# Two-layer transformer trunk with window pooling, local attention and gated feed-forward

A Trainium2 kernel in Tile, and a series of changes to it. Each change is traced through the code, then its result is given.

Layer 0 mixes tokens by banded window sums and `pool_linear`, layer 1 by windowed attention with sinks, and each layer ends in `gate_up`, which builds its products from seven block products, and `down`. TensorE multiplies operands split into a rounded and a remainder part, ScalarE and VectorE evacuate PSUM and normalise, GpSimd helps with splits, and DMAs stream the weights. The norms are generators in `background`, advanced by `tick()` between matmul groups and finished by `drain`. Tiles take slots of tagged pools: `wp` gives `w8` four slots, `xlp` gives `xl` three, `rawp` gives `raw` two, and `pguA` gives `g` four slots of two banks. The framework derives every semaphore from the order in which the code issues reads and writes of a tile, and a slot is reused once the last access of its tile is done.

## The inputs

The reference program's inputs, by name, type and shape:

~~~text
x: float32 [1, 1024, 1024]
meta_tokens: float32 [16, 1024]
norm_mix_pre: float32 [2, 1024]
norm_mix_post: float32 [2, 1024]
norm_ffn_pre: float32 [2, 1024]
norm_ffn_post: float32 [2, 1024]
pool_w: float32 [1, 4, 256, 256]
pool_scale: float32 [1, 1024]
kv_norm: float32 [1024]
w_k: float32 [1024, 128]
b_k: float32 [128]
w_v: float32 [1024, 128]
b_v: float32 [128]
w_q: float32 [1, 1024, 1024]
b_q: float32 [1, 1024]
w_o: float32 [1, 1024, 1024]
b_o: float32 [1, 1024]
sinks: float32 [1, 16]
rel_bias: float32 [32, 16]
w_gate_up: float32 [2, 1024, 5632]
w_down: float32 [2, 2816, 1024]
~~~

## The kernel

This version passes the check below. Parts that the changes do not touch are left out, as marked.

~~~python
import math
from contextlib import ExitStack
import concourse.bass as bass
import concourse.tile as tile
from concourse import mybir
from concourse.masks import make_identity
from concourse._compat import with_exitstack
F32 = mybir.dt.float32
F32R = mybir.dt.float32r
AF = mybir.ActivationFunctionType
ALU = mybir.AluOpType
P = 128
D = 1024
NK = D // P
L = 1040
NMETA = 16
DFF = 2816
NF = DFF // P
NH = 16
EPS = 1e-6
NEG = -1.0e30
WINDOWS = (2, 4, 8, 16)
CA = ((0, 528, 264), (528, 512, 512))
CB = ((16, 512, 512), (528, 512, 512))
C3 = float(3.0 * 2.0 ** (-2.0 / 3.0))
LNA = float(math.log(2.0) / -3.0)
(V_PRE0, V_POST0, V_FPRE0, V_FPOST0, V_KV, V_PRE1, V_POST1, V_FPRE1, V_FPOST1,
 V_SCALE, V_BO, V_BQ) = (8 * i for i in range(12))
V_BK, V_BV, V_SINK, NV = 96, 97, 98, 114
EW = 368
E_FROM, E_TO = 112, 256
BW = 240
WARM = 38
BASES = (0, 240, 480, 720, 800)
SQ_BUFS = 3
TAIL_POOL = ((0, 2, 4, 6), (0, 2, 4, 6), (1, 4))
TAIL_SUMMED = (8, 0)
TAIL_LAG = (1, 5, 0)
TAIL_AHEAD = (0, 0, 1)
SQUARE_DVE = ((0, 1),)
LO_POOL = ((1, 1), (2, 1))
MBAND_ENG = 'vggg'
TAIL = (slice(0, 256), slice(256, 512))
Q_FIRST = (12, 12)
ON_DVE = ("S2", "A22")
AHEAD = 2
FILL = (0.6, 3.8, 0.4)
FILL_S = 2.0
NORM_ENG = 'vvvv'
FILL_0 = (2.0, 4.0)
@with_exitstack
def trunk(ctx, tc, x_tok, x_ch, w_gu, w_dn, w_qkv, w_o, w_pool, vecs, bias, band, mband, out):
    nc = tc.nc
    PSUM = bass.MemoryType.PSUM
    cnt = [0]
    def name(s):
        cnt[0] += 1
        return f"{s}_{cnt[0]}"
    def pool(nm, bufs, side="left", space=None):
        kw = {} if space is None else {"space": space}
        if space is None:
            kw["side"] = side
        return tc.tile_pool(name=nm, bufs=bufs, reuse_waits="tile", **kw)
    dram = ctx.enter_context(tc.tile_pool(name="dram", bufs=1, space=bass.MemoryType.DRAM))
# ... lines 65 to 73 left out
    for st in range(3):
        for c in range(2):
            xs[st, c] = dram.tile([P, NK, CA[c][1]], F32, name=f"xs{st}{c}")
    for layer, ch in enumerate((CA, CB)):
        for c in range(2):
            actd[layer, c] = dram.tile([P, NF, ch[c][1]], F32, name=f"act{layer}{c}")
        held_d[layer] = dram.tile([P, Q_FIRST[layer], 2, ch[0][1]], F32, name=f"held{layer}")
    vec = const.tile([P, NV], F32, name="vec")
    nc.sync.dma_start(vec, vecs)
    nvec = const.tile([P, NV], F32, name="nvec")
    nc.vector.tensor_scalar(nvec, vec, -1.0, None, op0=ALU.mult)
    ones = const.tile([P, P], F32, name="ones")
    nc.vector.memset(ones, 1.0 / D)
    ident = const.tile([P, P], F32, name="ident")
    make_identity(nc, ident)
    epsb = const.tile([P, 1], F32, name="epsb")
    nc.vector.memset(epsb, EPS)
    lnab = const.tile([P, 1], F32, name="lnab")
# ... lines 92 to 94 left out
    def step():
        try:
            passed.append(next(background[0]))
        except StopIteration:
            background.pop(0)
            passed.clear()
    def tick(k=1):
        for _ in range(k):
            if background:
                step()
    def drain(mark=None):
        while background and (mark is None or mark not in passed):
            step()
    def push(gen):
        background.append(gen)
        return gen
    def drain_to(gen):
        while any(g is gen for g in background):
            step()
    def lnexp_table(after):
        ld = nc.scalar.preload_act_table_set("natural_log_exp_and_others")
        if after is not None:
            tc.add_manual_dep(ld.ins, after.ins.name,
                              mybir.DependencyInfo(mybir.DependencyClass.NoSync, mybir.DependencyReason.DATA),
                              reason="table for the norm")
        return ld
    def banks_of(newbank, n, s):
        if n == 2 * s and newbank is cur["shared"] and "two" in cur:
            t = cur["two"]()
            return [(t[:, i, :s], slice(i * s, i * s + s)) for i in range(2)]
        return [(newbank()[:, :s], slice(i, i + s)) for i in range(0, n, s)]
    def mm3(ps, wh, wl, xh, xl, first, last):
        for a, b, st, sp in ((wh, xh, first, False), (wh, xl, False, False), (wl, xh, False, last)):
            for t, sl in ps:
                nc.tensor.matmul(t, a, b[:, sl], start=st, stop=sp)
    def split(hi, lo, src, eng=None):
        nc.scalar.copy(hi, src)
        (eng or nc.vector).tensor_tensor(lo, src, hi.bitcast(F32), op=ALU.subtract)
    def load_w(src, gain=None, pl=None, tag="w8", eng=None):
        w = (pl or wp).tile([P, 2, 1024], F32R, tag=tag, name=name("w8"))
        raw = rawp.tile([P, 1024], F32, tag="raw", name=name("raw"))
        nc.sync.dma_start(raw, src)
        if gain is not None:
            k = gain.shape[-1]
            v = raw.rearrange("p (k n) -> p k n", k=k)
            nc.gpsimd.tensor_tensor(v, v, gain.unsqueeze(2).to_broadcast([P, k, 1024 // k]), op=ALU.mult)
        split(w[:, 0], w[:, 1], raw, eng or nc.gpsimd)
        return w
    def rstd(msrc, n, h, dst, after):
        l = tmp.tile([P, n], F32, tag="sq", name=name("l"), bufs=SQ_BUFS)
# ... lines 145 to 152 left out
    def mean_bc(ps, src, first=True, last=True):
        for t, sl in ps:
            mi = nc.tensor.matmul(t, ones, src[:, sl], start=first, stop=last)
        return mi
    class Squares:
        def __init__(self, n, s, newbank, eng=None, summed=None):
            self.n, self.s, self.newbank, self.eng = n, s, newbank, eng
            self.summed = (NK if summed is None else summed) if eng is not None else 0
            self.acc = tmp.tile([P, n], F32, tag="acc", name=name("acc"))
            self.k, self.wait, self.ps = 0, [], None
        def add(self, src):
            if self.summed and self.k == 0:
                nc.scalar.activation(self.acc, src, AF.Square)
            else:
                q = tmp.tile([P, self.n], F32, tag="sq", name=name("sq"), bufs=SQ_BUFS)
                nc.scalar.activation(q, src, AF.Square)
                if self.k < self.summed:
                    self.eng.tensor_tensor(self.acc, self.acc, q, op=ALU.add)
                else:
                    self.wait.append((q, self.k))
                    if len(self.wait) > 2:
                        self.pop()
            self.k += 1
        def start(self):
            if self.ps is None:
                self.ps = banks_of(self.newbank, self.n, self.s)
                if self.summed:
                    self.mi = mean_bc(self.ps, self.acc, True, self.summed == NK)
        def pop(self):
            self.start()
            q, k = self.wait.pop(0)
            self.mi = mean_bc(self.ps, q, k == 0, k == NK - 1)
        def mean(self):
            self.start()
            while self.wait:
                self.pop()
            return self.ps, self.mi, self.acc
    def whole(hi, lo):
        return lambda m: (hi[:, m], lo[:, m])
    def halves(t0, t1):
        return lambda m: ((t0, t1)[m // 4][:, m % 4], (t0, t1)[m // 4][:, 4 + m % 4])
    def split_x(dst, m, src, gpre, hi_eng="a"):
        hi, lo = dst(m)
        if gpre is None:
# ... lines 197 to 201 left out
        else:
            g = vec[:, gpre + m:gpre + m + 1]
            if hi_eng == "v":
                nc.vector.tensor_scalar(hi, src, g, None, op0=ALU.mult)
            else:
                nc.scalar.activation(hi, src, AF.Copy, scale=g)
            nc.vector.scalar_tensor_tensor(out=lo, in0=src, scalar=g, in1=hi.bitcast(F32),
                                           op0=ALU.mult, op1=ALU.subtract)
    def follow(ins, prev):
        if prev is not None:
            tc.add_manual_dep(ins.ins, prev.ins.name,
                              mybir.DependencyInfo(mybir.DependencyClass.NoSync, mybir.DependencyReason.DATA),
                              reason="order of the blocks")
    def post_norm(sq, lag, y, cols, gpost, xsrc, xdst, pre_nr=None, nr_out=None, dst=None, gpre=None,
                  bank2=None, res=None, lag_r=3, lag2=6, on_pool=(), ahead=0, hi_eng="a", pace=1, comb=None, xls=None):
        n = cols.stop - cols.start
        for _ in range(lag):
            yield
        ps, mi, h = sq.mean()
        R = nrp.tile([P, n], F32, tag="R", name=name("R"))
        if pre_nr is None:
            rstd(ps, n, h, R, mi)
        else:
            pn = pre_nr[:, cols]
            for t, sl in ps:
                mi = nc.vector.tensor_tensor(R[:, sl], t, pn[:, sl], op=ALU.mult)
            mi = nc.vector.tensor_tensor(R, R, pn, op=ALU.mult)
            rstd([(R, slice(0, n))], n, h, R, mi)
            nc.vector.tensor_tensor(R, R, pn, op=ALU.mult)
        for _ in range(lag_r):
            yield
# ... lines 233 to 239 left out
        def finish(z):
# ... lines 241 to 245 left out
            else:
                ins = nc.vector.tensor_tensor(x, x, y[:, m, cols], op=op)
                follow(ins, prev)
            if dst is not None:
                split_x(dst, m, x, gpre, hi_eng)
            if nr_out is not None:
                sq2.add(x)
            if i:
                nc.sync.dma_start(xdst[:, sl[k], cols], xl[k])
                if comb is not None:
                    combine(k, xl[k], gpre, n, *comb)
            return prev if m in on_pool else ins
        for z in range(NK):
            k, i = divmod(z, 2)
            m = pairs[k][i]
            if i == 0:
                if xls is not None:
                    xl[k] = xls[:, k % 2]
                    nc.sync.dma_start(xl[k], xsrc[:, sl[k], cols])
                elif res is None:
                    xl[k] = xlp.tile([P, 2, n], F32, tag="xl", name=name("xl"))
                    nc.sync.dma_start(xl[k], xsrc[:, sl[k], cols])
                else:
                    xl[k] = res[:, sl[k], cols]
            ym = y[:, m, cols]
            ins = nc.vector.scalar_tensor_tensor(out=ym, in0=ym, scalar=vec[:, gpost + m:gpost + m + 1], in1=R,
                                                 op0=ALU.mult, op1=ALU.mult)
            follow(ins, prev)
            prev = ins
            late.append(z)
            if len(late) > ahead:
                prev = finish(late.pop(0))
            for _ in range(pace):
                yield
        while late:
# ... lines 281 to 288 left out
    def combine(k, x, gpre, n, X, x0):
        n0 = x0.shape[-1]
        g1 = xlp.tile([P, 2, n0], F32, tag="xl", name=name("g1"))
        g0 = xlp.tile([P, 2, n0], F32, tag="xl", name=name("g0"))
# ... lines 293 to 299 left out
        def out(w, src):
            split(X[w][:, k], X[w][:, 4 + k], src)
# ... lines 302 to 310 left out
    def load_x(dst, src, n, gpre, hi_eng="a"):
        for m in range(NK):
            if m % 2 == 0:
                xl = xlp.tile([P, 2, n], F32, tag="xl", name=name("xl"))
                nc.sync.dma_start(xl, src[:, m:m + 2])
            split_x(dst, m, xl[:, m % 2], gpre, hi_eng)
            yield
    def newbig(n, dt=F32R):
        return big.tile([P, NK, n], dt, tag="big", name=name("big"))
    def nr_tile(store, c, n):
        def f():
            store[c] = nrp.tile([P, n], F32, tag=f"nr{c}", name=name("nr"))
            return store[c]
        return f
    def gate_up(layer, chunks, X, nr, bank, extra):
        n0, n1, s = chunks[0][1], chunks[1][1], chunks[0][2]
        ns = n0 // s
        ad = [actd[layer, c] for c in range(2)]
        ring = [wp.tile([P, 2, 2, 512], F32R, tag="w8", name=name("ring")) for _ in range(3)]
        slots = [t[:, i] for t in ring for i in range(2)]
        def sv(t):
            return t[:, :n0].rearrange("p (a b) -> p a b", a=ns)
        def prod(b, w, x, first):
            for k in range(4):
                for z, (i, j) in enumerate(((0, 0), (0, 1), (1, 0))):
                    for a in range(ns):
                        nc.tensor.matmul(b[:, a, :s], w[:, i, k * P:k * P + P], X[x][:, 4 * j + k, a * s:a * s + s],
                                         start=first and k == 0 and z == 0, stop=k == 3 and z == 2,
                                         skip_group_check=not first)
                if k % 2:
                    tick()
        def raw_block(q, k2):
            raw = rawp.tile([P, 1024], F32, tag="raw", name=name("raw"))
            nc.sync.dma_start(raw, w_gu[layer, q, k2])
            return raw
        def gate0(src, t):
            nc.vector.tensor_tensor(sv(t), src, sv(nr[0]), op=ALU.mult)
            nc.scalar.activation(t, t, AF.Silu, scale=-1.0)
# ... lines 349 to 351 left out
        def fetch(q, k2):
            if q < NF:
                if q % 2 == 0:
                    held_raw[q, k2] = raw_block(q, k2)
                else:
                    held_raw[q, k2] = more[:, k2]
                    nc.sync.dma_start(more[:, k2], w_gu[layer, q, k2])
        def raws(q):
            Q = blocks[q]
            if Q.w is None:
                G, U = held_raw.pop((q, 0)), held_raw.pop((q, 1))
                s1, s2 = (tmp.tile([P, 512], F32, tag="sq", name=name(x), bufs=SQ_BUFS) for x in ("s1", "s2"))
# ... lines 364 to 382 left out
        count = [0]
        def run(jobs):
            ready = []
            for t, (_, _, job) in enumerate(jobs):
                while len(ready) < min(len(jobs), t + len(slots) - 1):
                    q, what, _ = jobs[len(ready)]
                    ready.append(operand(q, what))
                job(ready[t])
        def first(qs):
            jobs = []
            def p1(q):
                def job(w):
                    Q = blocks[q] = Block()
                    Q.b = bank()
                    prod(Q.b, w, "B11", True)
                    Q.s1 = tmp.tile([P, n0], F32, tag="tmp", name=name("s1"))
                    nc.scalar.copy(sv(Q.s1), Q.b[:, :, :s])
                    nc.sync.dma_start(held_d[layer][:, q, 0], Q.s1)
                return job
            def p2(q):
                def job(w):
                    Q = blocks[q]
                    prod(Q.b, w, "B21", False)
                    t0 = tmp.tile([P, n0], F32, tag="tmp", name=name("t0"))
                    nc.scalar.copy(sv(t0), Q.b[:, :, :s])
                    nc.sync.dma_start(held_d[layer][:, q, 1], t0)
                return job
            for q in range(qs + 2):
                if q < qs:
                    jobs.append((q, 0, p1(q)))
                if q > 1:
                    jobs.append((q - 2, 1, p2(q - 2)))
            pair = {}
            def weights(t):
                if t % 2 == 0:
                    pair[0] = rawp.tile([P, 2, 512], F32, tag="raw", name=name("raw"))
                    for i in range(2):
                        q, half, _ = jobs[t + i]
                        nc.sync.dma_start(pair[0][:, i], w_gu[layer, q, 0, :, 512 * half:512 * half + 512])
                return pair[0][:, t % 2]
            return [(q, lambda t=t: weights(t), job) for t, (q, half, job) in enumerate(jobs)]
        def steps(q):
            Q = blocks[q] = Block()
            Q.w, full = None, q >= Q_FIRST[layer]
            def held():
                Q.st = xlp.tile([P, 2, n0], F32, tag="xl", name=name("st"))
                Q.s1, Q.t0 = Q.st[:, 0], Q.st[:, 1]
                if not full:
                    nc.sync.dma_start(Q.st, held_d[layer][:, q])
            Q.held = held
            def p6(w):
                Q.u2 = tmp.tile([P, n0], F32, tag="acc", name=name("u2"))
                Q.u3 = tmp.tile([P, n0], F32, tag="tmp", name=name("u3"))
                Q.b2 = bank()
                prod(Q.b2, w, "T2", True)
                v(sv(Q.u2), Q.b2[:, :, :s], sv(Q.s1), op=ALU.add)
            def p1(w):
                held()
                Q.b1 = bank()
                prod(Q.b1, w, "B11", True)
                nc.scalar.copy(sv(Q.s1), Q.b1[:, :, :s])
            def p2(w):
                prod(Q.b1, w, "B21", False)
                gate0(Q.b1[:, :, :s], Q.t0)
            def p5(w):
                Q.b3 = bank()
                prod(Q.b3, w, "T1", True)
                v(sv(Q.u3), Q.b3[:, :, :s], sv(Q.u3), op=ALU.add)
            def p7(w):
                prod(Q.b2, w, "T3", False)
                v(sv(Q.u3), Q.b2[:, :, :s], sv(Q.s1), op=ALU.add)
                if not full:
                    gate0(sv(Q.t0), Q.t0)
            def p4(w):
                prod(Q.b2, w, "T4", False)
                v(sv(Q.s1), Q.b2[:, :, :s], sv(Q.s1), op=ALU.add)
                v(Q.s1, Q.s1, Q.t0, op=ALU.mult)
                nc.sync.dma_start(ad[0][:, q], Q.s1)
                if q + 2 < nfirst:
                    blocks[q + 2].held()
            def p3(w):
                prod(Q.b3, w, "B22", False)
                v(sv(Q.u2), Q.b3[:, :, :s], sv(Q.u2), op=ALU.add)
                t1, a1 = Q.u2[:, :n1], Q.u3[:, :n1]
                nc.gpsimd.tensor_tensor(t1, t1, nr[1], op=ALU.mult)
                nc.scalar.activation(t1, t1, AF.Silu, scale=-1.0)
                v(a1, a1, t1, op=ALU.mult)
                nc.sync.dma_start(ad[1][:, q], a1)
            of = {"P6": (q, "S2", p6), "P1": (q, "A11", p1), "P2": (q, "A12", p2), "P5": (q, "S1", p5),
                  "P7": (q, "S3", p7), "P4": (q, "A22", p4), "P3": (q, "S4", p3)}
            if not full:
                del of["P1"], of["P2"]
            return of
        nfirst = Q_FIRST[layer]
        run(first(nfirst))
        drain()
        ex = extra()
        slots[:] = [ex[:, 1024 * i:1024 * i + 1024].rearrange("p (a b) -> p a b", a=2) for i in range(4)] + slots
        more = wp.tile([P, 2, 1024], F32, tag="w8", name=name("more"))
        count[0] = 0
        for q in range(2):
            fetch(q, 0)
            fetch(q, 1)
        jobs, last = [], {}
        for q in range(NF + 1):
            now = steps(q) if q < NF else {}
            of = {**now, **{x + "'": last[x] for x in ("P4", "P3") if x in last}}
            order = "P1 P6 P4' P3' P7 P5 P2" if q == NF - 1 else "P1 P6 P4' P3' P2 P7 P5"
            jobs += [of[x] for x in order.split() if x in of]
            last = now
        for q in range(2):
            blocks[q].held()
        run(jobs)
    def down(layer, chunks, passes, newd, wd, a2, ar, done):
        z = [0]
        def wt():
            z[0] += 1
            return (wd if z[0] % 3 == 0 else wp).tile([P, 2, 1024], F32R, tag="w8", name=name("w8"))
        for c, cols, ms, late, latek in passes:
# ... lines 502 to 504 left out
            def mm(m, k):
                if m not in held:
                    held[m] = banks_of(newd, n, s)
                a, w = kept[k]
                o = (m - ms[0]) * P
                mm3(held[m], w[:, 0, o:o + P], w[:, 1, o:o + P], a[:, 0], a[:, 1], k == 0, k == NF - 1)
            for k in range(NF):
                nw = len(ms) * P
                w = wt()
                raw = rawp.tile([P, nw], F32, tag="raw", name=name("raw"))
                nc.sync.dma_start(raw, w_dn[layer, k * P:(k + 1) * P, ms[0] * P:ms[0] * P + nw])
                split(w[:, 0, :nw], w[:, 1, :nw], raw, nc.gpsimd)
                a = a2.tile([P, 2, n], F32R, tag="a2", name=name("a2"))
                at = ar.tile([P, n], F32, tag="ar", name=name("ar"))
# ... lines 519 to 525 left out
                if k >= latek - 1:
# ... lines 527 to 529 left out
                    tick()
            done(c, cols, ms, held)
    nr, nra, xg, xa, chain = {}, {}, {}, {}, {}
    cur = {}
    def newbank():
        return cur["bank"]()
    cur["shared"] = newbank
    y1p = pool("y1A", 1, "right")
    y1pool = y1p.__enter__()
    with pool("y0A", 1, "right") as y0pool, pool("wdA", 2, "right") as wd, pool("actA", 2) as actp, \
            pool("ppaA", 4, space=PSUM) as ppa, pool("ppdA", 4, space=PSUM) as ppd:
        def newa():
            return ppa.tile([P, 512], F32, tag="a", name=name("a"))
        def newd():
            return ppd.tile([P, 512], F32, tag="d", name=name("d"))
        cur["bank"] = newd
        lnexp_table(None)
        warm = newa()
        for i in range(WARM):
            nc.tensor.matmul(warm[:, :P], ones, ones, start=True, stop=True)
        E = actp.tile([P, 4, EW], F32R, tag="act", name="E")
        nb = 4 * (E_TO - E_FROM)
        first = y0pool.tile([P, nb + 2048], F32, tag="y", name="first")
# ... lines 553 to 555 left out
        E0 = xlp.tile([P, 4, BW], F32R, tag="xl", name="E0")
        nc.vector.memset(E0.bitcast(F32), 0.0)
        xta = y1pool.tile([P, 4, 1024], F32, tag="y", name="xta")
        M, xb, xt, ph, plo = [], {}, {}, {}, {}
        def token_load(i, h):
            k = 2 * i + h
            t0 = BASES[i] - NMETA + P * h
            xt[i, h] = raw = xta[:, k % 6] if k % 6 < 4 else xtb[:, k % 6 - 4]
            if t0 < 0:
                nc.vector.memset(raw[:NMETA], 0.0)
                nc.sync.dma_start(raw[NMETA:], x_tok[:P - NMETA, :])
            else:
                nc.sync.dma_start(raw, x_tok[t0:t0 + P, :])
        def token_block(i, h):
            xb[i, h] = (wd if i == 0 else wp).tile([P, 2, 1024], F32R, tag="w8", name=name("xr"))
            hi, lo = xb[i, h][:, 0], xb[i, h][:, 1]
            raw = xt[i, h]
            sc = const.tile([P, 4], F32, tag="sc", name=name("sc"), bufs=4)
            if (i, h) in SQUARE_DVE:
                nc.vector.tensor_tensor_reduce(out=hi, in0=raw, in1=raw, scale=1.0, scalar=0.0, op0=ALU.mult,
                                               op1=ALU.add, accum_out=sc[:, 0:1])
            else:
                nc.scalar.activation(hi, raw, AF.Square, accum_out=sc[:, 0:1])
            nc.vector.tensor_scalar(sc[:, 1:2], sc[:, 0:1], 1.0 / D, EPS, op0=ALU.mult, op1=ALU.add)
            nc.scalar.activation(sc[:, 2:3], sc[:, 1:2], AF.Ln)
            nc.scalar.activation(sc[:, 2:3], sc[:, 2:3], AF.Exp, bias=lnab, scale=-0.5)
            nc.vector.tensor_tensor(sc[:, 1:2], sc[:, 1:2], sc[:, 2:3], op=ALU.mult)
            nc.vector.tensor_tensor(sc[:, 1:2], sc[:, 1:2], sc[:, 2:3], op=ALU.mult)
            nc.vector.scalar_tensor_tensor(out=sc[:, 3:4], in0=sc[:, 1:2], scalar=-C3, in1=sc[:, 2:3],
                                           op0=ALU.add, op1=ALU.mult)
            if (i, h) in LO_POOL:
                nc.vector.tensor_scalar(raw, raw, sc[:, 3:4], None, op0=ALU.mult)
                split(hi, lo, raw, nc.gpsimd)
                return
            nc.vector.tensor_scalar(hi, raw, sc[:, 3:4], None, op0=ALU.mult)
            nc.vector.scalar_tensor_tensor(out=lo, in0=raw, scalar=sc[:, 3:4], in1=hi.bitcast(F32),
                                           op0=ALU.mult, op1=ALU.subtract)
        def band_window(i, ticks=False):
            o0, o1 = BASES[i], BASES[i] + BW
            if i == 4:
                o0 += BW - (o1 - BASES[i - 1] - BW)
            for cb in range(NK):
                g, cs = cb // 2, slice(cb * P, (cb + 1) * P)
                ps = newd()[:, :BW]
                terms = []
                for h in range(2):
                    e = E[:, g, P * (1 - h):P * (1 - h) + BW] if (i, h) != (0, 0) else E0[:, g]
                    terms += [(xb[i, h][:, 0, cs], e), (xb[i, h][:, 1, cs], e)]
                if i == 0:
                    x0 = xb[0, 0]
                    terms += [(x0[:32, 0, cs], M[g][:, 0]), (x0[:32, 1, cs], M[g][:, 0]), (x0[:32, 0, cs], M[g][:, 1])]
                for z, (a, b) in enumerate(terms):
                    nc.tensor.matmul(ps, a, b, start=z == 0, stop=z == len(terms) - 1)
                for c in range(2):
                    a, b = max(o0, CA[c][0]), min(o1, CA[c][0] + CA[c][1])
                    if a < b:
                        sl = slice(a - CA[c][0], b - CA[c][0])
                        split(ph[c][:, cb, sl], plo[c][:, cb, sl], ps[:, a - BASES[i]:b - BASES[i]])
                if ticks:
                    tick()
        def pool_linear(c, ph, plo, y, wps, sq):
            _, n, s = CA[c]
            for m in range(NK):
                g, nb = m // 2, m % 2
                ps = banks_of(newa, n, s)
                for kc in range(2):
                    o = ((g % 2) * 2 + kc) * 256 + nb * P
                    w = wps[g // 2]
                    mm3(ps, w[:, 0, o:o + P], w[:, 1, o:o + P], ph[:, 2 * g + kc], plo[:, 2 * g + kc],
                        kc == 0, kc == 1)
                for t, sl in ps:
                    nc.scalar.activation(y[:, m, sl], t, AF.Copy, scale=vec[:, V_SCALE + m:V_SCALE + m + 1])
                sq.add(y[:, m])
                tick()
        for h in range(2):
            token_load(0, h)
        nc.sync.dma_start(Ef, band)
        for q in range(2):
            mf = xlp.tile([32, 2, 2, BW], F32, tag="xl", name=name("mf"))
            nc.sync.dma_start(mf, mband[:, 2 * q:2 * q + 2])
            for g in range(2):
                mr = tmp.tile([32, 2, BW], F32R, tag=("tmp", "acc")[q], name=name("mr"))
# ... lines 638 to 640 left out
                else:
                    (nc.gpsimd if e == "g" else nc.vector).tensor_copy(mr, mf[:, g])
                M.append(mr)
        for i in (1, 2):
            for h in range(2):
# ... lines 646 to 655 left out
        band_window(0)
        wps.append(load_w(w_pool[:, 1024:], vec[:, V_PRE0 + 4:V_PRE0 + 8], wd))
        band_window(1)
        for i in (3, 4):
# ... lines 660 to 663 left out
            for h in range(2):
                token_block(i, h)
        y0 = y0pool.tile([P, NK, 528], F32, tag="y", name="yp0")
        sq = Squares(528, 264, newa, nc.gpsimd)
        pool_linear(0, ph[0], plo[0], y0, wps, sq)
        X = {"B11": newbig(528), "B21": newbig(528)}
        chain[0] = push(post_norm(sq, 4, y0, slice(0, 528), V_POST0, x_ch[:, :, 0:528], xs[0, 0], None,
                                  nr_tile(nr, 0, 528), halves(X["B11"], X["B21"]), V_FPRE0, bank2=newbank, lag_r=5,
                                  lag2=12, hi_eng="v"))
        band_window(3, True)
        band_window(4, True)
        y1 = y1pool.tile([P, NK, 512], F32, tag="y", name="yp1")
        sq = Squares(512, 512, newbank, nc.gpsimd)
        pool_linear(1, ph[1], plo[1], y1, wps, sq)
        drain("x")
    sqa, kvw, w_ahead, ya_ffn = {}, {}, [], {}
    with pool("x2A", 1, "right") as p2, pool("x1A", 1, "right") as p1, pool("x3A", 1, "right") as p3, \
            pool("pguA", 4, space=PSUM) as pgu:
        def bank_a():
            return pgu.tile([P, 2, 512], F32, tag="g", name=name("g"))
        cur["bank"] = lambda: bank_a()[:, 0]
        cur["two"] = bank_a
        xls = wp.tile([P, 2, 2, 512], F32, tag="w8", name="xlsA")
        for t, pl in (("T2", p2), ("T1", p1), ("T3", p3)):
            X[t] = pl.tile([P, NK, 528], F32R, tag="x", name=name(t))
        X["B22"], X["T4"] = newbig(528), newbig(528)
        chain[1] = push(post_norm(sq, 4, y1, slice(0, 512), V_POST0, x_ch[:, :, 528:], xs[0, 1], None,
                                  nr_tile(nr, 1, 512), None, V_FPRE0, pace=4, comb=(X, xs[0, 0]), xls=xls))
        gate_up(0, CA, X, nr, bank_a, lambda: y1pool.tile([P, 4096], F32R, tag="y", name="extra"))
    y1p.__exit__(None, None, None)
    del cur["two"]
    with pool("arA", 3, "right") as ar, pool("a2A", 4, "right") as a2, pool("wdA2", 2, "right") as wd, \
            pool("pdnA", 8, space=PSUM) as pdn:
        def newd():
            return pdn.tile([P, 512], F32, tag="d", name=name("d"))
        cur["bank"] = newd
        def done_a(c, cols, ms, held):
            n = CA[c][1]
            if c not in ya_ffn:
                ya_ffn[c] = newbig(n, F32)
                sqa[c] = Squares(n, CA[c][2], newbank, nc.vector)
            y = ya_ffn[c]
            if c == 1:
                for i in range(2):
                    kvw[0, i] = load_w(w_qkv[8 + i], vec[:, V_KV:V_KV + NK], wp)
                for i in range(2):
                    w_ahead.append(load_w(w_qkv[i], vec[:, V_PRE1:V_PRE1 + NK], wp))
# ... lines 711 to 726 left out
    with pool("wdB", 2, "right") as wd, pool("wpb", 1, "right") as wpb_, pool("att", 2) as att, pool("pp_mm", 3, space=PSUM) as pp_mm, pool("pp_o", 1, space=PSUM) as pp_o, \
# ... lines 728 to 730 left out
        def bank(tag):
            return banks[tag].tile([P, 512], F32, tag=tag, name=name(tag))
        def spare(z):
            return wpb[0] if z else wp
        def newmm():
            return bank("mm")
        def newt():
            return bank("t")
# ... lines 739 to 742 left out
        KK = big.tile([P, 2, 2, L], F32R, tag="big", name="KK")
        V = att.tile([P, 2, 2, 6 * P], F32R, tag="V", name="V", bufs=1)
        w_order = []
        def w_load():
            if w_order:
                src, g = w_order.pop(0)
                w_ahead.append(load_w(src, None if g is None else vec[:, g:g + NK], wd))
        def w_next():
            w = w_ahead.pop(0)
            w_load()
            return w
        def kv_evac(c, which, i, ps):
# ... lines 755 to 757 left out
            if which == 0:
                t = tmp.tile([P, s], F32, tag="tmp", name=name("kt"))
# ... lines 760 to 769 left out
            else:
                if i == 0:
                    vts[c] = att.tile([P, n], F32, tag="vt", name=name("vt"), bufs=1)
                vT = vts[c]
                nc.vector.tensor_tensor(vT[:, sl], ps, nra[c][:, sl], op=ALU.mult)
                nc.scalar.activation(vT[:, sl], vT[:, sl], AF.Identity, scale=-1.0, bias=vec[:, V_BV:V_BV + 1])
        def kv_proj(c):
            t0, n, s = CA[c]
            hi, lo = xa[c]
            held = []
            for which in range(2):
                w = kvw[c, which] if c == 0 else w_next()
                for i in range(n // s):
                    sl = slice(i * s, (i + 1) * s)
                    ps = bank("s" if c == 0 and which == 0 else "mm")[:, :s]
                    for k in range(NK):
                        mm3([(ps, slice(0, s))], w[:, 0, k * P:(k + 1) * P], w[:, 1, k * P:(k + 1) * P],
                            hi[:, k, sl], lo[:, k, sl], k == 0, k == NK - 1)
                        if c == 0 and (2 * which + i, k) == (2, 1):
                            drain_to(chain[2])
                        if k % 4 == 3 and k < NK - 1:
                            yield 12 * s * 0.00042
                    held.append((c, which, i, ps))
                    while held and c in nra:
                        kv_evac(*held.pop(0))
                    yield 12 * s * 0.00042
        vts = {}
        def v_block(c, j):
            a = 0 if j == 0 else NMETA + P * (j - 1)
            rows = NMETA if j == 0 else P
            r = 64 + P * (j % 5)
            ps = bank("t")
            nc.tensor.transpose(ps[:rows, :P], vts[c][:, a - CA[c][0]:a - CA[c][0] + rows], ident)
            pv = ps[:rows, :P].rearrange("p (k d) -> p k d", k=2)
            hv = V[:rows, :, 0, r:r + 64]
            nc.scalar.copy(hv, pv)
            nc.vector.tensor_tensor(V[:rows, :, 1, r:r + 64], pv, hv.bitcast(F32), op=ALU.subtract)
# ... lines 807 to 809 left out
        def q_proj(u):
# ... lines 811 to 815 left out
            for j in range(2):
# ... lines 817 to 823 left out
                t = tmp.tile([P, 512], F32, tag="tmp", name=name("qt"))
                nc.vector.tensor_tensor(t, ps, nra[c][:, sl], op=ALU.mult)
                if q is None:
                    qs[u] = q = spare(u in (2, 4, 6)).tile([P, 4, 512], F32R, tag="w8", name=name("qs"))
# ... lines 828 to 833 left out
        def o_proj(u):
# ... lines 835 to 855 left out
            if u == 3:
                background.append(post_norm(sqo[0], 2, ya[0], slice(0, 512), V_POST1, *res[0], None,
                                            nr_tile(nr, 0, 512), lag2=20))
        def window(blk):
            u, b = divmod(blk, 4)
            c, hg = units[u]
            g = 4 * c + b
            q0 = NMETA + P * g
            w0, nw = (0, 144) if g == 0 else (q0 - P, 256)
            return u, b, c, hg, g, w0, nw
        def scores(blk):
            u, b, c, hg, g, w0, nw = window(blk)
            kv = hg // 2
            q, bt = qs[u], bs[u]
            p = att.tile([P, 4, 257], F32, tag="p", name=name("p"), bufs=AHEAD + 1)
            sm = att.tile([P, 3, 4], F32, tag="sm", name=name("sm"), bufs=4)
            nm, su, ri = (sm[:, i] for i in range(3))
            nsk = nvec[:, V_SINK + 4 * hg:V_SINK + 4 * hg + 4]
            nc.scalar.copy(p[:, :, nw], nsk)
            se = [bank("s"), bank("s")]
            for j in range(2):
                for z, (ql, kl) in enumerate(((0, 0), (0, 1), (1, 0))):
                    for e in range(2):
                        hs = slice(64 * e, 64 * e + 64)
                        nc.tensor.matmul(se[e][:, 256 * j:256 * j + nw], q[hs, 2 * ql + j, P * b:P * b + P],
                                         KK[hs, kv, kl, w0:w0 + nw], start=z == 0, stop=z == 2)
            for j in range(2):
                for e in range(2):
                    hd = 2 * j + e
                    nc.vector.tensor_tensor_reduce(out=p[:, hd, :nw], in0=se[e][:, 256 * j:256 * j + nw],
                                                   in1=bt[:, hd, 256 - nw:], scale=-1.0,
                                                   scalar=nsk[:, hd:hd + 1], op0=ALU.add, op1=ALU.min,
                                                   accum_out=nm[:, hd:hd + 1])
            for hd in range(4):
                nc.scalar.activation(p[:, hd, :nw + 1], p[:, hd, :nw + 1], AF.Exp, bias=nm[:, hd:hd + 1], scale=-1.0,
                                     accum_out=su[:, hd:hd + 1])
            nc.vector.reciprocal(ri, su)
            for hd in range(4):
                if NORM_ENG[hd] == "a":
                    nc.scalar.activation(p[:, hd, :nw], p[:, hd, :nw], AF.Copy, scale=ri[:, hd:hd + 1])
                else:
                    e = nc.vector if NORM_ENG[hd] == "v" else nc.gpsimd
                    e.tensor_scalar(p[:, hd, :nw], p[:, hd, :nw], ri[:, hd:hd + 1], None, op0=ALU.mult)
            st[blk] = p
        def probs_t(blk):
            u, b, c, hg, g, w0, nw = window(blk)
            p = st.pop(blk)
            pT = (wpb[0] if wpb else wp).tile([P, 2, 2, 512], F32R, tag="pT" if wpb else "w8", name=name("pT"))
            for k, (r, o) in enumerate(((nw - P, 0), (P, nw - P))):
                ps = bank("t")
                for i, hd in enumerate((0, 2, 1, 3)):
                    nc.tensor.transpose(ps[:r, i * P:(i + 1) * P], p[:, hd, o:o + r], ident)
                split(pT[:r, 0, k], pT[:r, 1, k], ps[:r])
            st[blk] = pT
        def weighted(blk):
            u, b, c, hg, g, w0, nw = window(blk)
            kv = hg // 2
            pT = st.pop(blk)
            po = bank("o")
            i = 0
            for k in range(2):
# ... lines 917 to 925 left out
            if b == 0:
                os_[u] = spare(u == 7).tile([P, 2, 2, 512], F32R, tag="w8", name=name("oT"))
# ... lines 928 to 935 left out
        def fill(t):
            credit[0] += t
            while credit[0] > 0 and fillers:
                try:
                    credit[0] -= next(fillers[0])
                    tick()
                except StopIteration:
                    fillers.pop(0)
            credit[0] = min(credit[0], 0.0)
        def bias_load(u):
            bs[u] = att.tile([P, 4, 256], F32, tag="bias", name=name("bias"))
            hg = units[u][1]
            nc.sync.dma_start(bs[u], bias[:, 4 * hg:4 * hg + 4, :])
# ... lines 949 to 958 left out
        def first_v():
            for hl in range(2):
                nc.gpsimd.memset(V[:, :, hl].rearrange("p k (a b) -> p k a b", b=P)[:, :, :, 0:64].bitcast(F32), 0.0)
            for j, t in enumerate(q_proj(0)):
                if 0 < j < 6:
                    v_block(0, j - 1)
                yield t
# ... lines 966 to 974 left out
        for u in range(nu):
            for b in range(4):
# ... lines 977 to 989 left out
                if blk == 28:
                    drain()
                    X = {"B11": newbig(512), "B21": newbig(512)}
# ... lines 993 to 999 left out
                fill(FILL[1])
                weighted(blk)
                tick()
                fill(FILL[2])
        fillers.append(o_proj(nu - 1))
        fill(1000)
        drain()
    with pool("x2B", 1, "right") as p2, pool("x1B", 1, "right") as p1, pool("x3B", 1, "right") as p3, \
            pool("x4B", 1, "right") as p4, pool("pguB", 8, space=PSUM) as pgu:
        def bank_b():
            return pgu.tile([P, 1, 512], F32, tag="g", name=name("g"))
        cur["bank"] = lambda: bank_b()[:, 0]
        xls = wp.tile([P, 2, 2, 512], F32, tag="w8", name="xlsB")
        for t, pl in (("T2", p2), ("T1", p1), ("T3", p3), ("T4", p4)):
            X[t] = pl.tile([P, NK, 512], F32R, tag="x", name=name(t))
        X["B22"] = newbig(512)
        sqo[1].newbank = newbank
        chain[1] = push(post_norm(sqo[1], 2, ya[1], slice(0, 512), V_POST1, *res[1], None, nr_tile(nr, 1, 512),
                                  None, V_FPRE1, bank2=newbank, pace=4, comb=(X, res[0][1]), xls=xls))
        gate_up(1, CB, X, nr, bank_b, lambda: newbig(512).rearrange("p a b -> p (a b)"))
    with pool("arB", 3, "right") as ar, pool("a2B", 4, "right") as a2, pool("wdB2", 2, "right") as wd, \
            pool("pdnB", 8, space=PSUM) as pdn:
        def newd():
            return pdn.tile([P, 512], F32, tag="d", name=name("d"))
        cur["bank"] = newd
        yb, rx, sqb = {}, {}, {}
        def done_b(c, cols, ms, held):
            o = out[:, :, 512 * c:512 * c + 512]
            if c not in rx:
                yb[c], rx[c] = newbig(512, F32), newbig(512, F32)
                nc.sync.dma_start(rx[c], res[c][1])
            y = yb[c]
            parts = (cols,) if c == 0 else TAIL
# ... lines 1033 to 1051 left out
def _bucket(d):
    if d < 16:
        return d
    v = math.log(d / 16.0) / math.log(8.0) * 16.0
    return min(31, 16 + int(v))
# ... lines 1057 to 1075 left out
def kernel(**inputs):
# ... lines 1077 to 1079 left out
    I = {k: np.asarray(v) for k, v in inputs.items()}
# ... lines 1081 to 1083 left out
    def col(v):
        return v.reshape(-1, P).T
    vecs = np.concatenate(
        [col(I["norm_mix_pre"][0]), col(I["norm_mix_post"][0]), col(I["norm_ffn_pre"][0]), col(I["norm_ffn_post"][0]),
         col(I["kv_norm"]), col(I["norm_mix_pre"][1]), col(I["norm_mix_post"][1]), col(I["norm_ffn_pre"][1]),
         col(I["norm_ffn_post"][1]), col(I["pool_scale"][0]), col(I["b_o"][0]), col(I["b_q"][0]),
         col(I["b_k"]), col(I["b_v"]), np.tile(I["sinks"][0][None, :], (P, 1))], axis=1)
    def kblocks(w):
        n = w.shape[1] // P
        return c(w.reshape(NK, P, n, P).transpose(2, 1, 0, 3).reshape(n, P, NK * P))
# ... lines 1094 to 1109 left out
    args = [nc.dram_tensor(k, v.shape, mybir.dt.from_np(v.dtype), kind="ExternalInput").ap() for k, v in arrays.items()]
    args.append(nc.dram_tensor("out", (P, NK, 1024), F32, kind="ExternalOutput").ap())
# ... lines 1112 to 1117 left out
~~~

## The check

Each version is built for the chip and then run in the instruction-level simulator with its race detector on. The run must end, and the outputs must be finite and agree with the reference within bounds. A version can fail by a data race (a PSUM bank conflict among them), a semaphore race, a deadlock, NaN or inf, wrong values, a read of memory that it has not written, or a refusal by the build. The simulator fills memory that was never written with NaN and refuses most reads of bytes that still belong to an earlier tile. Tile gives a tile its slot at its first write; tiles of one tag take their slots in the order in which the code first writes them, while other ready work may be reordered; a deadlock over slots is found when the kernel is built.

## Change 1, to the kernel above

~~~diff
--- before.py
+++ after.py
@@ -477,7 +477,7 @@
         run(first(nfirst))
         drain()
         ex = extra()
-        slots[:] = [ex[:, 1024 * i:1024 * i + 1024].rearrange("p (a b) -> p a b", a=2) for i in range(4)] + slots
+        slots[:] = [ex[:, 1024 * i:1024 * i + 1024].rearrange("p (a b) -> p a b", a=2) for i in range(4)] + slots[2:]
         more = wp.tile([P, 2, 1024], F32, tag="w8", name=name("more"))
         count[0] = 0
         for q in range(2):
~~~

The change leaves the two halves of the first `ring` tile out of the list `slots` used after `extra()`, so the second `run` cycles through eight slots in place of ten. Two things are to be checked: whether every operand's last matmul is placed ahead of the write that reuses its entry in `slots`, and whether `more` can get a `w8` slot of `wp` without a wait that never ends.

`run` makes operands while `len(ready) < min(len(jobs), t + len(slots) - 1)`. With eight entries the newest operand made in front of job `t` has index `t + 6`, and it reuses the entry of operand `t - 2`. An operand is read only inside its own `job(ready[t])`, and job `t - 2` has already been issued, so its last matmul stands ahead of the write and the derived dependency holds the write back. In the first round, entries 4 to 7 are the halves of `ring[1]` and `ring[2]`, whose earlier readers all belong to `run(first(nfirst))`.

`more` is first written by `fetch(1, 0)`. The `w8` tiles of `wp` in front of it are `xls` and three `ring` tiles, which fill four slots. `xls` serves only the norm that `drain()` has finished issuing, and `ring[0]` has its last reader in the first `run`. From here on only `ring[1]`, `ring[2]` and `more` are used, three tiles for four slots. The wait of `more` therefore depends only on work issued earlier and ends.

Verdict: it passes the check.

Result: the version passed the check.

## Change 2, on top of change 1

~~~diff
--- before.py
+++ after.py
@@ -213,7 +213,7 @@
                               mybir.DependencyInfo(mybir.DependencyClass.NoSync, mybir.DependencyReason.DATA),
                               reason="order of the blocks")
     def post_norm(sq, lag, y, cols, gpost, xsrc, xdst, pre_nr=None, nr_out=None, dst=None, gpre=None,
-                  bank2=None, res=None, lag_r=3, lag2=6, on_pool=(), ahead=0, hi_eng="a", pace=1, comb=None, xls=None):
+                  bank2=None, res=None, lag_r=3, lag2=6, on_pool=(), ahead=0, hi_eng="a", pace=1, comb=None):
         n = cols.stop - cols.start
         for _ in range(lag):
             yield
@@ -259,10 +259,7 @@
             k, i = divmod(z, 2)
             m = pairs[k][i]
             if i == 0:
-                if xls is not None:
-                    xl[k] = xls[:, k % 2]
-                    nc.sync.dma_start(xl[k], xsrc[:, sl[k], cols])
-                elif res is None:
+                if res is None:
                     xl[k] = xlp.tile([P, 2, n], F32, tag="xl", name=name("xl"))
                     nc.sync.dma_start(xl[k], xsrc[:, sl[k], cols])
                 else:
@@ -326,7 +323,7 @@
         n0, n1, s = chunks[0][1], chunks[1][1], chunks[0][2]
         ns = n0 // s
         ad = [actd[layer, c] for c in range(2)]
-        ring = [wp.tile([P, 2, 2, 512], F32R, tag="w8", name=name("ring")) for _ in range(3)]
+        ring = [wp.tile([P, 2, 2, 512], F32R, tag="w8", name=name("ring")) for _ in range(4)]
         slots = [t[:, i] for t in ring for i in range(2)]
         def sv(t):
             return t[:, :n0].rearrange("p (a b) -> p a b", a=ns)
@@ -683,12 +680,11 @@
             return pgu.tile([P, 2, 512], F32, tag="g", name=name("g"))
         cur["bank"] = lambda: bank_a()[:, 0]
         cur["two"] = bank_a
-        xls = wp.tile([P, 2, 2, 512], F32, tag="w8", name="xlsA")
         for t, pl in (("T2", p2), ("T1", p1), ("T3", p3)):
             X[t] = pl.tile([P, NK, 528], F32R, tag="x", name=name(t))
         X["B22"], X["T4"] = newbig(528), newbig(528)
         chain[1] = push(post_norm(sq, 4, y1, slice(0, 512), V_POST0, x_ch[:, :, 528:], xs[0, 1], None,
-                                  nr_tile(nr, 1, 512), None, V_FPRE0, pace=4, comb=(X, xs[0, 0]), xls=xls))
+                                  nr_tile(nr, 1, 512), None, V_FPRE0, pace=4, comb=(X, xs[0, 0])))
         gate_up(0, CA, X, nr, bank_a, lambda: y1pool.tile([P, 4096], F32R, tag="y", name="extra"))
     y1p.__exit__(None, None, None)
     del cur["two"]
@@ -785,7 +781,7 @@
                     for k in range(NK):
                         mm3([(ps, slice(0, s))], w[:, 0, k * P:(k + 1) * P], w[:, 1, k * P:(k + 1) * P],
                             hi[:, k, sl], lo[:, k, sl], k == 0, k == NK - 1)
-                        if c == 0 and (2 * which + i, k) == (2, 1):
+                        if c == 0 and (2 * which + i, k) == (1, 1):
                             drain_to(chain[2])
                         if k % 4 == 3 and k < NK - 1:
                             yield 12 * s * 0.00042
@@ -1009,13 +1005,12 @@
         def bank_b():
             return pgu.tile([P, 1, 512], F32, tag="g", name=name("g"))
         cur["bank"] = lambda: bank_b()[:, 0]
-        xls = wp.tile([P, 2, 2, 512], F32, tag="w8", name="xlsB")
         for t, pl in (("T2", p2), ("T1", p1), ("T3", p3), ("T4", p4)):
             X[t] = pl.tile([P, NK, 512], F32R, tag="x", name=name(t))
         X["B22"] = newbig(512)
         sqo[1].newbank = newbank
         chain[1] = push(post_norm(sqo[1], 2, ya[1], slice(0, 512), V_POST1, *res[1], None, nr_tile(nr, 1, 512),
-                                  None, V_FPRE1, bank2=newbank, pace=4, comb=(X, res[0][1]), xls=xls))
+                                  None, V_FPRE1, bank2=newbank, pace=4, comb=(X, res[0][1])))
         gate_up(1, CB, X, nr, bank_b, lambda: newbig(512).rearrange("p a b -> p (a b)"))
     with pool("arB", 3, "right") as ar, pool("a2B", 4, "right") as a2, pool("wdB2", 2, "right") as wd, \
             pool("pdnB", 8, space=PSUM) as pdn:
~~~

The change removes `xls`, lets `post_norm` load its residual into `xl` tiles of `xlp`, gives `ring` a fourth tile, and moves `drain_to(chain[2])` earlier in `kv_proj`. Two things are to be checked: whether the `xl` slots suffice for `post_norm`, `combine`'s `g1` and `g0`, and `held`, and whether `chain[2]` can finish at the new point with the slots and banks then held.

In `post_norm` one pair holds `xl[k]`, and `combine` adds `g1` and `g0`: three `xl` tiles for three slots. `ahead` is 0 for `chain[1]`, so `finish` of the pair's second block, with its `combine`, is issued before the next `xl[k]` is loaded, and that load waits only on earlier work. `held` runs after `drain()`. Blocks 0 and 1 start with two `Q.st`; `p4` asks for the next after its last read of `Q.s1`, and from block 12 on `p1` opens one while only the previous block's is alive. Two slots cover that. The four `ring` tiles fill `w8`; `slots[2:]` retires `ring[0]`, which leaves its slot to `more`.

`CA[0]` has `n // s` equal to 2, so `(1, 1)` is reached in the second key half. `kv_proj` then holds no more than two `"s"` banks and no `"mm"` bank, whereas the third group at `(2, 1)` also has an `"mm"` bank open. `drain_to` issues all remaining steps of `chain[2]` there. While `nra[0]` does not exist yet, the same two `"s"` banks are held at `(2, 1)` too, so these steps find no bank taken here that was free at the old point, where the version passed, and none of them waits on later `kv_proj` work.

Verdict: it passes the check.

Result: the version passed the check.

## Change 3, on top of change 2

~~~diff
--- before.py
+++ after.py
@@ -404,11 +404,11 @@
                     nc.scalar.copy(sv(t0), Q.b[:, :, :s])
                     nc.sync.dma_start(held_d[layer][:, q, 1], t0)
                 return job
-            for q in range(qs + 2):
+            for q in range(qs + 1):
                 if q < qs:
                     jobs.append((q, 0, p1(q)))
-                if q > 1:
-                    jobs.append((q - 2, 1, p2(q - 2)))
+                if q:
+                    jobs.append((q - 1, 1, p2(q - 1)))
             pair = {}
             def weights(t):
                 if t % 2 == 0:
~~~

In `first`, the change issues `p2` of a block one block after its `p1` instead of two. Two things are to be checked: whether each `p2` accumulates into `Q.b` only after `p1`'s copy to `Q.s1` has read it, and whether `weights` still pairs every job with its own half of `w_gu` and `X["B21"]` is complete when the first `p2` reads it.

`p1(q)` ends its product with `stop` and then issues `nc.scalar.copy(sv(Q.s1), Q.b[:, :, :s])`. The jobs now run `p1(0)`, `p1(1)`, `p2(0)`, `p1(2)`, `p2(1)`, so `p1(q + 1)`, or `p2(10)` for the last block, stands between `p1(q)` and `p2(q)`. The copy is issued before `p2(q)` writes the same tile, and the derived dependency makes those matmuls wait for it. `p2` passes `first` as False, so none of its matmuls starts a group. The Trainium skill's page "PSUM — Partial Sum Buffer" states that such a matmul adds where the written bits are set, and `p1` set them. No other group uses the tile in between, since `p1(q + 1)` takes its own `bank()` and `p2(q - 1)` writes the previous block's tile.

There are 24 jobs. `weights(t)` at even `t` loads one half each for `jobs[t]` and `jobs[t + 1]`, read from the finished list, and returns `pair[0][:, t % 2]`; every job therefore gets its own `q` and `half`. In layer 0 `X["B21"]` is written in four of the eight block steps of `chain[0]`, which its 4 + 5 + 8 yields place within the 24 ticks in front of `drain("x")` and so before `gate_up`; in layer 1 a full `drain()` precedes. The first `p2` reads complete data.

Verdict: it passes the check.

Result: the version passed the check.

## Change 4, on top of change 2

~~~diff
--- before.py
+++ after.py
@@ -119,9 +119,6 @@
                               reason="table for the norm")
         return ld
     def banks_of(newbank, n, s):
-        if n == 2 * s and newbank is cur["shared"] and "two" in cur:
-            t = cur["two"]()
-            return [(t[:, i, :s], slice(i * s, i * s + s)) for i in range(2)]
         return [(newbank()[:, :s], slice(i, i + s)) for i in range(0, n, s)]
     def mm3(ps, wh, wl, xh, xl, first, last):
         for a, b, st, sp in ((wh, xh, first, False), (wh, xl, False, False), (wl, xh, False, last)):
@@ -404,11 +401,11 @@
                     nc.scalar.copy(sv(t0), Q.b[:, :, :s])
                     nc.sync.dma_start(held_d[layer][:, q, 1], t0)
                 return job
-            for q in range(qs + 2):
+            for q in range(qs + 1):
                 if q < qs:
                     jobs.append((q, 0, p1(q)))
-                if q > 1:
-                    jobs.append((q - 2, 1, p2(q - 2)))
+                if q:
+                    jobs.append((q - 1, 1, p2(q - 1)))
             pair = {}
             def weights(t):
                 if t % 2 == 0:
@@ -530,7 +527,6 @@
     cur = {}
     def newbank():
         return cur["bank"]()
-    cur["shared"] = newbank
     y1p = pool("y1A", 1, "right")
     y1pool = y1p.__enter__()
     with pool("y0A", 1, "right") as y0pool, pool("wdA", 2, "right") as wd, pool("actA", 2) as actp, \
@@ -679,7 +675,6 @@
         def bank_a():
             return pgu.tile([P, 2, 512], F32, tag="g", name=name("g"))
         cur["bank"] = lambda: bank_a()[:, 0]
-        cur["two"] = bank_a
         for t, pl in (("T2", p2), ("T1", p1), ("T3", p3)):
             X[t] = pl.tile([P, NK, 528], F32R, tag="x", name=name(t))
         X["B22"], X["T4"] = newbig(528), newbig(528)
@@ -687,7 +682,6 @@
                                   nr_tile(nr, 1, 512), None, V_FPRE0, pace=4, comb=(X, xs[0, 0])))
         gate_up(0, CA, X, nr, bank_a, lambda: y1pool.tile([P, 4096], F32R, tag="y", name="extra"))
     y1p.__exit__(None, None, None)
-    del cur["two"]
     with pool("arA", 3, "right") as ar, pool("a2A", 4, "right") as a2, pool("wdA2", 2, "right") as wd, \
             pool("pdnA", 8, space=PSUM) as pdn:
         def newd():
~~~

The change removes the two-bank tile path from `banks_of`, so each part takes its own `newbank()` tile, and issues `p2` in `first` one block after `p1`. Two things are to be checked: whether the four `g` slots of `pguA` cover the open `Q.b` tiles together with the norms' mean tiles, and whether `p2` adds to `Q.b` only after `p1`'s copy has read it.

`pguA` has four `g` slots. In `first` the order is now `p1(q)`, `p2(q - 1)`, so the open tiles are `Q.b` of blocks `q - 1` and `q`, two slots; the copy in `p2(q - 1)` closes the older one before `p1(q + 1)` asks for a bank. A norm over 528 columns with `s` 264 now calls `newbank()` twice, and each call takes a whole `bank_a()` tile, two slots. A 512-column norm takes one. Generators run one at a time, since `step` advances only `background[0]`, so the most is 2 + 2 = 4. `drain()` empties `background` before the second `run`, where at `P6` the tiles `b1` and `b2` of block `q` and `b2` and `b3` of block `q - 1` make four without any mean.

`p1` issues its ScalarE copy of `Q.b` to `Q.s1`, then at least one product of another block is issued into another tile, and only then `p2(q)` writes `Q.b` with `first` False. The copy is an earlier reader of the tile, so the adding matmuls wait for it and `Q.s1` keeps the first product alone.

Verdict: it passes the check.

Result: the version passed the check.

## Change 5, on top of change 2

~~~diff
--- before.py
+++ after.py
@@ -661,7 +661,7 @@
             for h in range(2):
                 token_block(i, h)
         y0 = y0pool.tile([P, NK, 528], F32, tag="y", name="yp0")
-        sq = Squares(528, 264, newa, nc.gpsimd)
+        sq = Squares(528, 264, newa)
         pool_linear(0, ph[0], plo[0], y0, wps, sq)
         X = {"B11": newbig(528), "B21": newbig(528)}
         chain[0] = push(post_norm(sq, 4, y0, slice(0, 528), V_POST0, x_ch[:, :, 0:528], xs[0, 0], None,
@@ -680,6 +680,7 @@
             return pgu.tile([P, 2, 512], F32, tag="g", name=name("g"))
         cur["bank"] = lambda: bank_a()[:, 0]
         cur["two"] = bank_a
+        xls = wp.tile([P, 2, 2, 512], F32, tag="w8", name="xlsA")
         for t, pl in (("T2", p2), ("T1", p1), ("T3", p3)):
             X[t] = pl.tile([P, NK, 528], F32R, tag="x", name=name(t))
         X["B22"], X["T4"] = newbig(528), newbig(528)
~~~

The change builds the first chunk's `Squares` without an engine, so its squares are summed by matmuls into `newa` banks, and allocates an `xlsA` tile that is passed to nothing. Two things are to be checked: whether the `sq` tiles left in `wait` after `pool_linear` are popped before their slots are needed, and whether the `ppaA` banks suffice while the mean's two stay open.

Without an engine `summed` is 0, so each `add` appends its `sq` tile to `wait` and pops the oldest once three are there. `SQ_BUFS` is 3: the fourth square needs the slot of the first, whose `mean_bc` matmul has been issued by then. After eight adds, squares 6 and 7 remain and hold two slots. Up to the fifth step of `chain[0]`, the code issues only matmuls and splits of `band_window(3, True)`, which write no `sq` tile. That step calls `sq.mean()`, which pops both in front of the `l` tile of `rstd`. No `sq` write waits on a later reader.

`ppaA` has four banks. The third `add` calls `start` and takes two of them; each turn of `pool_linear(0)` takes two more and evacuates them by ScalarE into `y` before the next turn asks. That is 2 + 2 = 4. `rstd` reads the mean in that same fifth step, eleven ticks before `band_window(4, True)` ends and `pool_linear(1)` asks `newa` for banks. `xlsA` is never written, so it takes no `w8` slot.

Verdict: it passes the check.

Result: the version passed the check.

## Change 6, on top of change 2

~~~diff
--- before.py
+++ after.py
@@ -323,7 +323,7 @@
         n0, n1, s = chunks[0][1], chunks[1][1], chunks[0][2]
         ns = n0 // s
         ad = [actd[layer, c] for c in range(2)]
-        ring = [wp.tile([P, 2, 2, 512], F32R, tag="w8", name=name("ring")) for _ in range(4)]
+        ring = [wp.tile([P, 2, 2, 512], F32R, tag="w8", name=name("ring")) for _ in range(3)]
         slots = [t[:, i] for t in ring for i in range(2)]
         def sv(t):
             return t[:, :n0].rearrange("p (a b) -> p a b", a=ns)
@@ -474,7 +474,7 @@
         run(first(nfirst))
         drain()
         ex = extra()
-        slots[:] = [ex[:, 1024 * i:1024 * i + 1024].rearrange("p (a b) -> p a b", a=2) for i in range(4)] + slots[2:]
+        slots[:] = [ex[:, 1024 * i:1024 * i + 1024].rearrange("p (a b) -> p a b", a=2) for i in range(4)] + slots
         more = wp.tile([P, 2, 1024], F32, tag="w8", name=name("more"))
         count[0] = 0
         for q in range(2):
@@ -624,6 +624,8 @@
                     nc.scalar.activation(y[:, m, sl], t, AF.Copy, scale=vec[:, V_SCALE + m:V_SCALE + m + 1])
                 sq.add(y[:, m])
                 tick()
+            while sq.wait:
+                sq.pop()
         for h in range(2):
             token_load(0, h)
         nc.sync.dma_start(Ef, band)
@@ -661,7 +663,7 @@
             for h in range(2):
                 token_block(i, h)
         y0 = y0pool.tile([P, NK, 528], F32, tag="y", name="yp0")
-        sq = Squares(528, 264, newa, nc.gpsimd)
+        sq = Squares(528, 264, newa)
         pool_linear(0, ph[0], plo[0], y0, wps, sq)
         X = {"B11": newbig(528), "B21": newbig(528)}
         chain[0] = push(post_norm(sq, 4, y0, slice(0, 528), V_POST0, x_ch[:, :, 0:528], xs[0, 0], None,
@@ -670,7 +672,7 @@
         band_window(3, True)
         band_window(4, True)
         y1 = y1pool.tile([P, NK, 512], F32, tag="y", name="yp1")
-        sq = Squares(512, 512, newbank, nc.gpsimd)
+        sq = Squares(512, 512, newbank)
         pool_linear(1, ph[1], plo[1], y1, wps, sq)
         drain("x")
     sqa, kvw, w_ahead, ya_ffn = {}, {}, [], {}
~~~

The change returns `ring` to three tiles, keeps all its halves in `slots`, sums both chunks' squares by matmul, and pops every waiting square at the end of `pool_linear`. Two things are to be checked: whether the mean banks of each `Squares` remain valid until its `post_norm` reads them, and whether `ring` and `more` together fit the `w8` slots of `wp`.

`Squares(512, 512, newbank)` now has `summed` 0, so the third `add` in `pool_linear(1)` pops and calls `start` while `cur["bank"]` is `newd`. Its mean takes a `ppdA` bank, read only by `rstd` in `chain[1]`, after that pool has closed. `pguA`, four tiles of two banks, spans all eight PSUM banks, so one `g` slot covers the held bank.

Three `ring` tiles and `more` fit the four `w8` slots.

`chain[1]` stands behind `chain[0]`, whose 4 + 5 + 8 + 12 yields outlast 24 ticks. The second mean of `chain[0]` is thus a `g` tile beside three open `Q.b`: all four slots. The one on the held bank waits for `rstd` of `chain[1]`. That `rstd` writes an `l` of tag `sq`, which must follow the `l` of `chain[0]`, which needs its second mean, at or behind the blocked tile. Later `g` tiles are first written behind the blocked one, so products stop, `ring` halves are not freed, and two `raw` tiles stay held while `weights` wants a third. `R` never arrives, so `xl`, `g1` and `g0` keep three `xl` slots from the next pair's load.

Verdict: it deadlocks.

Result: the version deadlocked.

~~~text
DeadlockException: Deadlock detected!
Tile raw_163_1219 (needed by I-1220, InstDMACopy from kernel.py::418) is waiting for a slot of tag 'raw' of pool 'rawp' (bufs=2); all of that tag's slots are held by raw_152_1082, raw_159_1157.
Tile xl_181_1444 (needed by I-1445, InstDMACopy from kernel.py::264) is waiting for a slot of tag 'xl' of pool 'xlp' (bufs=3); all of that tag's slots are held by g0_176_1361, g1_175_1360, xl_169_1287.
If the tiles on a line above must be live at the same time, raise bufs= for their tag or give some of them another tag.
  line 1109, in kernel: with tile.TileContext(nc, schedule_with_timeline_sim=True) as tc:
~~~

## Change 7, on top of change 2

~~~diff
--- before.py
+++ after.py
@@ -624,6 +624,8 @@
                     nc.scalar.activation(y[:, m, sl], t, AF.Copy, scale=vec[:, V_SCALE + m:V_SCALE + m + 1])
                 sq.add(y[:, m])
                 tick()
+            while sq.wait:
+                sq.pop()
         for h in range(2):
             token_load(0, h)
         nc.sync.dma_start(Ef, band)
@@ -661,7 +663,7 @@
             for h in range(2):
                 token_block(i, h)
         y0 = y0pool.tile([P, NK, 528], F32, tag="y", name="yp0")
-        sq = Squares(528, 264, newa, nc.gpsimd)
+        sq = Squares(528, 264, newa)
         pool_linear(0, ph[0], plo[0], y0, wps, sq)
         X = {"B11": newbig(528), "B21": newbig(528)}
         chain[0] = push(post_norm(sq, 4, y0, slice(0, 528), V_POST0, x_ch[:, :, 0:528], xs[0, 0], None,
@@ -680,6 +682,7 @@
             return pgu.tile([P, 2, 512], F32, tag="g", name=name("g"))
         cur["bank"] = lambda: bank_a()[:, 0]
         cur["two"] = bank_a
+        xls = wp.tile([P, 2, 2, 512], F32, tag="w8", name="xlsA")
         for t, pl in (("T2", p2), ("T1", p1), ("T3", p3)):
             X[t] = pl.tile([P, NK, 528], F32R, tag="x", name=name(t))
         X["B22"], X["T4"] = newbig(528), newbig(528)
~~~

The change sums the first chunk's squares by matmul, pops all waiting squares at the end of `pool_linear`, and allocates an `xlsA` tile that nothing uses. Two things are to be checked: whether the `ppaA` banks suffice while the first chunk's mean stays open until `post_norm` reads it, and whether the added loop leaves the second chunk's `Squares` to take its bank in `mean()`.

`Squares(528, 264, newa)` has `summed` 0. Its third `add` pops the first square, and `start` takes two of the four `ppaA` banks. Each turn of `pool_linear(0)` needs two more, which ScalarE copies into `y` before the next turn writes: 2 + 2 = 4. The new loop pops squares 6 and 7, so the sum ends with `k == NK - 1` and no `sq` slot stays held. `chain[0]` has `lag` 4, so its fifth step, inside the eight ticks of `band_window(3, True)`, calls `mean()`, which finds `ps` set, and `rstd` reads it. `pool_linear(1)` asks `newa` for banks only after sixteen ticks, with `ppaA` still open.

The second chunk's `Squares` keeps `nc.gpsimd`, so `summed` is `NK`. Its first `add` writes `acc` and the other seven go through `self.eng.tensor_tensor`; `wait` stays empty and the added loop makes no trip. `ps` is still None when `chain[1]` calls `mean()`, so the bank comes from `bank_a` in `pguA`, the pool then open. `xlsA` is never written and takes no slot.

Verdict: it passes the check.

Result: the version passed the check.
